# A change to a kernel

A Trainium2 kernel in raw Bass. Each change is traced through the code before it is run; then its result is given, and at the end why.

## The inputs

From the reference program:

~~~python
D_MODEL = 1024
BATCH = 1
SEQ = 256
DEPTH = 2
GRID_W = 64
CTX_LEN = 256
EPS = 1e-6
NEG_INF = -1e30
NA_HEADS = 8
NA_HEAD_DIM = 64
NA_WIDTH = NA_HEADS * NA_HEAD_DIM
NA_KH = 8
NA_KW = 16
SGU_GROUPS = 8
SGU_WIDTH = D_MODEL - NA_WIDTH
SGU_GROUP_DIM = SGU_WIDTH // SGU_GROUPS
SGU_CHUNK = 128
HYB_IN = 3 * NA_WIDTH + 2 * SGU_WIDTH
RET_HEADS = 8
RET_QK_DIM = D_MODEL // RET_HEADS
RET_V_DIM = 2 * RET_QK_DIM
RET_QK_WIDTH = RET_HEADS * RET_QK_DIM
RET_V_WIDTH = RET_HEADS * RET_V_DIM
RET_CHUNK = 128
RET_IN = 2 * RET_QK_WIDTH + 2 * RET_V_WIDTH
ROPE_BASE = 10000.0
D_FF = 2816
CONV_W = 3
N_EVEN = (DEPTH + 1) // 2
N_ODD = DEPTH // 2
N_META = 16
A_HEADS = 4
A_WIDTH = D_MODEL
A_HEAD_DIM = A_WIDTH // A_HEADS
A_CHUNK = 64
B_WIDTH = D_MODEL
B_BLOCKS = 8
B_BLOCK_DIM = B_WIDTH // B_BLOCKS
B_CONV = 4
LRU_C = 8.0
C_HEADS = D_MODEL // 128
C_QK_DIM = D_MODEL // (2 * C_HEADS)
C_V_DIM = 2 * C_QK_DIM
ROT_DIM = C_QK_DIM // 4
ROPE_THETA = 500000.0
Q_BLOCK = 128
def setup_inputs(seed=0):
    out = dict(first_inputs(seed))
    for name, value in second_inputs(seed + 1).items():
        if name != "x":
            out[name + "_2"] = value
    return out
def setup_inputs(seed=0):
    import zlib
    import numpy as np
    out = dict(_drawn_inputs(seed))
    spreads = {}
    factors = {'na_rpb': 21.572,
     'ffn_conv_b': 3.295,
     'lru_conv_b_2': 3.748,
     'lru_b_r_2': 64.0,
     'lru_b_i_2': 63.764,
     'c_lambda_2': 8.0,
     'c_subln_2': 3.688}
    for name, (base, spread) in spreads.items():
        noise = np.random.default_rng([zlib.crc32(name.encode()), seed]).standard_normal(out[name].shape)
        drawn = base * np.exp(spread * noise) if base else spread * noise
        out[name] = __import__('jax').numpy.asarray(drawn.astype(out[name].dtype))
    for name, factor in factors.items():
        out[name] = (out[name] * factor).astype(out[name].dtype)
    return out
~~~

## The kernel

This version passes the check below. Parts that the changes do not touch are left out, as marked.

~~~python
from contextlib import ExitStack
import math
import numpy as np
import concourse.bass as bass
from concourse import mybir
F32 = mybir.dt.float32
F32R = mybir.dt.float32r
ALU = mybir.AluOpType
ACT = mybir.ActivationFunctionType
AX = mybir.AxisListType
P = 128
D = 1024
DC = D // P
SEQ = 256
CTX = 256
META = 16
T1 = CTX + SEQ
T2 = META + SEQ
LAT = CTX
# ... lines 20 to 22 left out
FFH = 11
MLH = 16
# ... lines 25 to 29 left out
    at, n = {}, 0
# ... lines 31 to 36 left out
        at[name] = n
# ... lines 38 to 48 left out
PROJ = [
# ... lines 50 to 54 left out
    Proj("ffn0_in0", FFH, 8, 2, T1), Proj("ffn0_out0", 8, FFH, 1, T1),
    Proj("ffn0_in1", FFH, 8, 2, T1), Proj("ffn0_out1", 8, FFH, 1, T1),
    Proj("ret_k", 4, 8, 2, T1), Proj("ret_q", 4, 8, 2, SEQ), Proj("ret_v", 8, 8, 2, T1, kind="tok"),
    Proj("ret_g", 8, 8, 2, SEQ, kind="pair", freed_by="act"), Proj("ret_out", 8, 16, 1, SEQ),
    Proj("ffn1_in0", FFH, 8, 2, SEQ), Proj("ffn1_out0", 8, FFH, 1, SEQ),
    Proj("ffn1_in1", FFH, 8, 2, SEQ), Proj("ffn1_out1", 8, FFH, 1, SEQ),
# ... lines 61 to 63 left out
    Proj("mlp0_in0", 8, 8, 2, T2), Proj("mlp0_out0", 8, MLH, 1, T2),
    Proj("mlp0_in1", 8, 8, 2, T2), Proj("mlp0_out1", 8, MLH, 1, T2),
# ... lines 66 to 69 left out
    Proj("mlp1_in0", 8, 8, 2, SEQ), Proj("mlp1_out0", 8, MLH, 1, SEQ),
    Proj("mlp1_in1", 8, 8, 2, SEQ), Proj("mlp1_out1", 8, MLH, 1, SEQ),
# ... lines 72 to 74 left out
    half, before = {"act": 0, "dve": 0}, None
# ... lines 76 to 80 left out
        before = before if p.solo else None
# ... lines 82 to 119 left out
            for b in range(2):
                body(Step(p, i, first + b))
    for s in range(first + 2 * pairs, p.n):
        body(Step(p, None, s))
def stack_kernel(nc, t, out, layers):
    proj = _number(layers)
    ctx = ExitStack()
    with ctx:
        base = 16512
        def at(name, shape, offset, dt=F32):
            assert offset + 4 * int(np.prod(shape[1:])) <= 229344 - base, name
            return nc.alloc_sbuf_tensor_at(name, shape, dt, offset=base + offset)
        KB = 1024
        w_raw = at("w_raw", [P, 2, SLOT], 0)
        w_hi = at("w_hi", [P, 2, SLOT], 16 * KB, F32R)
        w_lo = at("w_lo", [P, 2, SLOT], 32 * KB, F32R)
        X = at("X", [P, DC, T1], 48 * KB)
        HB = 4352 * 4
        h0 = 64 * KB
        c0 = h0 + 2 * HB
        at_const = [c0]
        def const(name, shape):
            t = at(name, shape, at_const[0])
            at_const[0] += (4 * int(np.prod(shape[1:])) + 31) // 32 * 32
            return t
        vec = const("vec", [P, NVEC])
        ident = const("ident", [P, P])
        ones = const("ones", [P, P])
        swap_ret = const("swap_ret", [P, P])
        swap_c = const("swap_c", [P, P])
        head_sel = const("head_sel", [P, 4, P])
        one_row = const("one_row", [P, T2])
        rope_ret = const("rope_ret", [P, 2, SEQ])
        cvec = at("cvec", [P, DC, 62], at_const[0])
        rope_c = const("rope_c", [P, 2, T2])
        dist = const("dist", [P, SEQ])
# ... lines 156 to 166 stand in the diff
        sq = at("sq", [P, 2, T1], nt0 + 2 * KB)
        root = at("root", [P, T1], nt0 + 6 * KB)
        rstd = at("rstd", [P, T1], nt0 + 8 * KB)
        nt = at("nt", [P, 2, T1], nt0 + 10 * KB)
        n32 = at("n32", [P, 2, T1], nt0 + 14 * KB)
        ada_first = [at(f"ada_first{i}", [P, SLOT], o) for i, o in enumerate(
            (nt0 + 18 * KB, A + 50 * KB, A, A + 8 * KB, A + 16 * KB, A + 24 * KB, A + 34 * KB, A + 42 * KB))]
        ada_ring = at("ada_ring", [P, 2, SLOT], nt0 + 18 * KB)
        ada_rows = [at("ada_rows0", [P, 2, 256], A + 32 * KB), at("ada_rows1", [P, 1, 256], h0 + 16 * KB + 64)]
        sq2 = at("sq2", [P, 2, T2], A + 85 * KB)
        sq2_acc = at("sq2_acc", [P, T2], A + 88 * KB)
        root2 = at("root2", [P, T2], A + 90 * KB)
        rstd2 = at("rstd2", [P, T2], A + 92 * KB)
# ... lines 180 to 189 stand in the diff
        hid2 = at("hid2", [P, 2, 2, T2], A + 72 * KB)
        g_sb = at("g_sb", [P, 4, T1], A + 16 * KB)
        u_sb = at("u_sb", [P, 4, T1], A + 52 * KB)
        v_sb = at("v_sb", [P, 4, 512], A)
        k_sb = at("k_sb", [P, 4, T1], A + 24 * KB)
        q_sb = at("q_sb", [P, 4, T1], A + 32 * KB)
        rpb = at("rpb", [P, 8, 6, GRID_W], A + 40 * KB)
        sgu_w = at("sgu_w", [P, 8, P], A + 52 * KB)
        sgu_b = at("sgu_b", [P, 4, P], A + 56 * KB)
        gT = at("gT", [P, 4, 512], A + 62 * KB)
        sgu_x = at("sgu_x", [P, 512], A + 70 * KB)
        s_sb = at("s_sb", [P, 2, 2, T1], A + 8 * KB)
        pT = at("pT", [P, 2, 2, 4, SEQ], A + 60 * KB)
        SG_hi, SG_lo = at("SGhi", [P, 4, T1], A + 16 * KB, F32R), at("SGlo", [P, 4, T1], A + 52 * KB, F32R)
# ... lines 204 to 220 stand in the diff
        og = at("og", [P, 8, T2], A + 26 * KB)
        xb = at("xb", [P, 8, T2], A + 35 * KB)
        gate = at("gate", [P, 8, T2], A + 44 * KB)
        vT = at("vT", [P, 3, D], A + 53 * KB)
        l_t1 = at("l_t1", [P, 2, T2], A + 78 * KB - 256)
        IF = at("IF", [P, 12, T2], A + 65 * KB)
        c_mask = at("c_mask", [P, 2, T2], A + 80 * KB)
        lru_w = at("lru_w", [P, 2, 8, P], A + 84 * KB)
        m0, m1 = h0 + 8 * 4 * T2, h0 + HB + 8 * 4 * T2
        m_Dk = at("m_Dk", [P, 3, T2], m0)
        m_P = at("m_P", [P, 3, T2], m0 + 12 * T2)
        m_E = at("m_E", [P, T2], m0 + 24 * T2)
        m_ad = at("m_ad", [P, T2], m0 + 28 * T2)
        m_h = at("m_h", [P, 2, T2], m1)
        m_sqr = at("m_sqr", [P, 2, T2], m1 + 8 * T2)
        m_rt = at("m_rt", [P, 2, T2], m1 + 16 * T2)
        l_e2 = at("l_e2", [P, 2, T2], m1 + 24 * T2)
        cq = at("cq", [P, 8, T2], A)
        ck = at("ck", [P, 8, T2], A + 9 * KB)
        cvF = at("cvF", [P, 8, T2], A + 18 * KB)
        cvT = at("cvT", [P, 3, D], A + 27 * KB)
        c_sb = at("c_sb", [P, 3, 2, T2], A + 39 * KB)
        cP = at("cP", [P, 2, 3, SEQ], A + 46 * KB)
        c_rope = at("c_rope", [P, 2, 2, T2], A + 53 * KB)
        co = at("co", [P, 4, SEQ], A + 58 * KB)
        csq = at("csq", [P, 2, SEQ], A + 62 * KB)
        crt = at("crt", [P, 4, SEQ], A + 64 * KB)
        c_table = at("c_table", [P, 2, T2], A + 69 * KB)
        wk = ctx.enter_context(nc.psum_tensor("wk", [P, 4, 512], F32))
        acc = ctx.enter_context(nc.psum_tensor("acc", [P, 4, 512], F32))
        sems = {}
        def sem(name):
            sems[name] = ctx.enter_context(nc.semaphore(name))
            return sems[name]
        w_loaded = [sem("w_loaded0"), sem("w_loaded1")]
        hi_done, lo_done = sem("w_hi_done"), sem("w_lo_done")
# ... lines 257 to 296 left out
        def split_hi(act, st, halves=(0, 1)):
# ... lines 298 to 304 left out
            for i, (a, b) in enumerate(((0, q.cut), (q.cut, q.width))):
                if i in halves:
                    act.activation(w_hi[:, r, a:b], w_raw[:, r, a:b], ACT.Copy).then_inc(hi_done, 1)
# ... lines 308 to 317 left out
        def split_first(eng):
            q = layers[0]
            for i, (a, b) in enumerate(((0, q.cut), (q.cut, q.width))):
                if eng is nc.scalar:
                    eng.wait_ge(w_loaded[0], 16)
                    eng.activation(w_hi[:, 0, a:b], w_raw[:, 0, a:b], ACT.Copy).then_inc(hi_done, 1)
# ... lines 324 to 335 left out
        def project(pe, name, x_hi, x_lo, need=None, after=None, fill=None, ks=None):
            p = proj[name]
            if fill and not after:
                after = lambda s: None
            def slot(st):
                r = st.parity()
                if p.solo:
                    pass
                elif st.i is not None or st.s >= 2:
                    pe.wait_ge(freed[p.freed_by], p.freed0 + st.s - 1)
                elif p.bank_of[st.s]:
                    pe.wait_ge(freed[p.bank_of[st.s][0]], p.bank_of[st.s][1])
                order = [(c, k) for c in range(p.tiles) for k in range(p.K)]
                first = need is not None and st.i is None and st.b == 0
                last = p.K - 1
                if first:
                    order.sort(key=lambda ck: (ks or range(p.K)).index(ck[1]))
                    last = order[-1][1]
                for j, (c, k) in enumerate(order):
                    o = acc_tile(p, r, c)
                    if p.solo and k == 0 and c % (p.tiles // 2) == 0:
                        solo_bank(pe, p, st.s, c // (p.tiles // 2))
                    if c == 0:
                        if k in (0, p.half):
                            pe.wait_ge(lo_done, 2 * st.s + (2 * p.slot0 + (1 if k == 0 else 2)))
                        if first:
                            need(k)
                    if p.kind == "tok":
                        w = slice(k * 256, k * 256 + 256)
                        toks = slice(P * c, P * c + P)
                        pe.matmul(o, x_hi(k)[:, toks], w_hi[:, r, w], start=k == 0, stop=False)
                        pe.matmul(o, x_hi(k)[:, toks], w_lo[:, r, w], start=False, stop=False)
                        mm = pe.matmul(o, x_lo(k)[:, toks], w_hi[:, r, w], start=False, stop=k == last)
                    else:
                        w = slice((k * p.C + c) * P, (k * p.C + c + 1) * P)
                        pe.matmul(o, w_hi[:, r, w], x_hi(k), start=k == 0, stop=False)
                        pe.matmul(o, w_hi[:, r, w], x_lo(k), start=False, stop=False)
                        mm = pe.matmul(o, w_lo[:, r, w], x_hi(k), start=False, stop=k == last)
                    if k == last:
                        mm.then_inc(acc_ready, 1)
                    if fill:
                        fill(st.s, j)
            each_slot(pe, p, slot, peel=True, after=after)
# ... lines 379 to 438 left out
        def act_ada_pair(act, i):
# ... lines 440 to 442 left out
            act.activation(ada_rows[0][:, i % 2, :], wk[:, 1 + i % 2, 0:256], ACT.Copy).then_inc(ada_staged, 1)
        def act_ada(act, first, last):
            for s in range(first, last):
                n, a, b, _ = ada_group(s - ADA_FIRST)
                act.wait_ge(ada_used, s + 1)
                if s - ADA_FIRST == b - 1:
                    if n >= 1:
                        act.wait_ge(ada_done, ADA_PAIRS + n)
                    act.activation(ada_rows[1][:, 0, :], wk[:, 2, 0:256], ACT.Copy).then_inc(ada_staged, 1)
# ... lines 452 to 454 left out
        def pe_ada_first(pe):
            pe.wait_ge(s_cvec, 1)
            for i in range(ADA_PAIRS):
# ... lines 458 to 465 left out
                for c in range(2):
                    o = wk[:, 3, 0:32].rearrange("p (j x) -> p j x", j=2)[:, :, 4 * i + 2 * c:4 * i + 2 * c + 2]
                    mm = pe.matmul(o, ada_rows[0][:, i % 2, c * P:(c + 1) * P],
# ... lines 469 to 478 left out
        def pe_ada_close(pe, g):
# ... lines 480 to 483 left out
            for c in range(2):
                o = wk[:, 3, x:x + 4 * w].rearrange("p (j x) -> p j x", x=4)[:, :, 2 * c:2 * c + 2]
                mm = pe.matmul(o, ada_rows[1][:, 0, c * P:(c + 1) * P], V("pad", 0, 2 * w).rearrange("p (j s) -> p j s", s=2),
# ... lines 487 to 502 left out
        def dve_plain(dve, name, after=None):
# ... lines 504 to 548 left out
        NORMS = [(T1, 0, BOTH, ada_gain(0, 0), ada_shift(0, 0)), (T1, 0, BOTH, ada_gain(0, 2), ada_shift(0, 3)),
                 (T1, 0, BOTH, ada_gain(1, 0), ada_shift(1, 0)), (SEQ, LAT, ONLY, ada_gain(1, 2), ada_shift(1, 3))]
# ... lines 551 to 555 left out
        n32_ready, hhi_ready, h_ready = sem("norm_out_ready"), sem("h_hi_ready"), sem("h_ready")
# ... lines 557 to 572 left out
                p = proj[("ab_out1", "mlp0_out1", None, "mlp1_out1")[j - 5]]
                eng.wait_ge(freed["dve"], p.freed0 + c // p.C + 1)
            if j == 4:
                eng.wait_ge(s_meta, 5 * 16)
        def squares_of(j):
            return (sq4, None, root4) if j == 4 else (sq2, sq2_acc, root2)
        def pe_norm(pe, j, between=None):
            n = NORMS[j][0]
            for c in range(DC):
                pe.wait_ge(nsq_ready, DC * j + c + 1)
                pe.matmul(wk[:, 0, 0:n], ones[:, :], sq[:, c % 2, 0:n], start=c == 0, stop=c == DC - 1)\
                    .then_inc(nsq_used, 1)
                if between:
                    between(c)
        def act_norm(act, j, meanwhile=None, between=None):
            n, x0, groups, gain, shift = NORMS[j]
            if j == 0:
                act.wait_ge(s_vec, 16)
            for c in range(DC):
                x_ready_for(act, j, c)
                if c >= 2:
                    act.wait_ge(nsq_used, DC * j + c - 1)
                act.activation(sq[:, c % 2, 0:n], X[:, c, x0:x0 + n], ACT.Square).then_inc(nsq_ready, 1)
                if between:
                    between(c)
            act.wait_ge(nsq_used, DC * (j + 1))
            act.activation(root[:, 0:n], wk[:, 0, 0:n], ACT.Sqrt, bias=V("eps"), scale=1.0 / D).then_inc(root_ready, 1)
            if meanwhile:
                meanwhile()
            act.wait_ge(s_gain, (4, 6, 8, 9)[j])
            for c in range(DC):
                act.wait_ge(nt_ready, DC * j + c + 1)
                if c >= 2:
                    act.wait_ge(h_ready, DC * j + c - 1)
                for i, (s, a, b) in enumerate(groups):
                    kw = {} if shift is None else {"bias": shift(s, c)}
# ... lines 609 to 615 stand in the diff
            dve.reciprocal(rstd[:, 0:n], root[:, 0:n]).then_inc(rstd_ready, 1)
            if meanwhile:
                meanwhile()
# ... lines 619 to 625 stand in the diff
                    dve.wait_ge(n32_ready, DC * j + c - 1)
                dve.tensor_tensor(nt[:, c % 2, 0:n], X[:, c, x0:x0 + n], rstd[:, 0:n], ALU.mult).then_inc(nt_ready, 1)
                if c >= 1:
                    lo(c - 1)
            lo(DC - 1)
        WIDTH = {4: T2, 5: T2, 6: T2, 7: SEQ, FINAL: SEQ}
        def act_scaled(act, j, c):
            sq2, sq2_acc, root2 = squares_of(j)
            x_ready_for(act, j, c)
            act.wait_ge(nsq_used, DC * j + c - 1 if c >= 2 else DC * j)
            if j == FINAL:
                x = X[:, c, CTX:T1]
                act.activation(sq2[:, c % 2, 0:SEQ], x, ACT.Square).then_inc(nsq_ready, 1)
                act.activation(last[:, c, :], x, ACT.Identity, scale=NORMS[j][3](0, c)).then_inc(hhi_ready, 1)
                return
            n = WIDTH[j]
            x = X[:, c, T1 - n:T1]
            act.activation(sq2[:, c % 2, 0:n], x, ACT.Square).then_inc(nsq_ready, 1)
            act.activation(H_hi[T2][:, c, 0:n], x, ACT.Identity, scale=NORMS[j][3](0, c)).then_inc(hhi_ready, 1)
        def dve_scaled(dve, j, c):
            n = WIDTH[j]
            dve.wait_ge(hhi_ready, DC * j + c + 1)
            dve.scalar_tensor_tensor(H_lo[T2][:, c, 0:n], X[:, c, T1 - n:T1], NORMS[j][3](0, c),
                                     H_hi[T2][:, c, 0:n].bitcast(F32), ALU.mult, ALU.subtract).then_inc(h_ready, 1)
        def pool_square_sum(pool, j):
            sq2, sq2_acc, root2 = squares_of(j)
            n = WIDTH[j]
            for c in range(1, DC - 2):
                pool.wait_ge(nsq_ready, DC * j + c + 1)
                if c > 1:
                    pool.wait_ge(nsq_used, DC * j + c)
                pool.tensor_tensor(sq2_acc[:, 0:n], sq2[:, 0, 0:n] if c == 1 else sq2_acc[:, 0:n], sq2[:, c % 2, 0:n], ALU.add)\
                    .then_inc(nsq_used, 2 if c == 1 else 1)
        def pe_square_chunk(pe, j, c):
            sq2, sq2_acc, root2 = squares_of(j)
            n = WIDTH[j]
# ... lines 662 to 682 left out
        def final_norm(eng, by_pool):
            eng.wait_ge(rstd_ready, FINAL + 1)
            for c in range(DC):
                if (c in BY_POOL) == by_pool:
                    eng.wait_ge(hhi_ready, DC * FINAL + c + 1)
# ... lines 688 to 694 left out
        def act_first_norm(act):
            def hi(i):
                act.wait_ge(s_gain, i + 1)
                for c in (2 * i, 2 * i + 1):
# ... lines 699 to 702 left out
                    act.activation(n32[:, c % 2, a:b], nt[:, c % 2, a:b], ACT.Identity, scale=ada_gain(0, 0)(s, c),
                                   bias=ada_shift(0, 0)(s, c)).then_inc(n32_ctx, 1)
                for c in (2 * i, 2 * i + 1):
                    act.wait_ge(n32_ctx, c + 1)
                    act.wait_ge(n32_ready, c + 1)
                    act.activation(H_hi[T1][:, c, :], n32[:, c % 2, :], ACT.Copy).then_inc(hhi_ready, 1)
# ... lines 709 to 718 left out
            hi(0)
            act_ada_pair(act, 2)
            hi(1)
            split_first(act)
            act_ada_pair(act, 3)
            hi(2)
            hi(3)
        def dve_first_norm(dve):
# ... lines 727 to 741 left out
            for i in range(4):
                dve_mod_first(dve, i)
                dve.wait_ge(s_gain, i + 1)
                for c in (2 * i, 2 * i + 1):
                    dve.wait_ge(nt_ready, c + 1)
                    if c >= 2:
                        dve.wait_ge(hhi_ready, c - 1)
                    s, a, b = BOTH[1]
                    dve.tensor_scalar(n32[:, c % 2, a:b], nt[:, c % 2, a:b], ada_gain(0, 0)(s, c), ada_shift(0, 0)(s, c),
# ... lines 751 to 755 left out
                for c in (2 * i, 2 * i + 1):
                    dve.wait_ge(hhi_ready, c + 1)
                    dve.tensor_tensor(H_lo[T1][:, c, :], n32[:, c % 2, :], H_hi[T1][:, c, :].bitcast(F32),
# ... lines 759 to 761 left out
        def h_need(pe, j):
            return lambda k: pe.wait_ge(h_ready, DC * j + k + 1)
        RES = [(T1, 0, BOTH, (0, 1), "hyb_out"), (T1, 0, BOTH, (0, 3), "ffn0_out1"),
               (SEQ, LAT, ONLY, (1, 1), "ret_out"), (SEQ, LAT, ONLY, (1, 3), "ffn1_out1")]
# ... lines 766 to 849 left out
        def act_ffn_in(act, layer, half, after=None):
            p = proj[ffn_name(layer, half, "in")]
            n, f0 = p.T, (2 * layer + half) * FFH
            def slot(st):
                split_hi(act, st)
                f, r = st.s + f0, st.parity()
                for c in range(2):
# ... lines 857 to 859 left out
                    m = st.s + (22 * c + FFH * half)
# ... lines 861 to 866 left out
        def dve_ffn_in(dve, layer, half):
            p = proj[ffn_name(layer, half, "in")]
            n, f0 = p.T, (2 * layer + half) * FFH
            def seqs(ap, a, b):
                return ap.rearrange("p (q t) -> p q t", t=SEQ)[:, :, a:b]
            def slot(st):
                split_lo(dve, st)
                f, r = st.s + f0, st.parity()
                for c in range(2):
                    dve.wait_ge(conv_mid, 2 * f + c + 1)
                    o = cgu[:, r, c, 0:n]
                    w = Vd("conv_w", st.s + (22 * c + FFH * half + layer * 3 * 44))
                    dve.scalar_tensor_tensor(seqs(o, 1, SEQ), seqs(acc_tile(p, r, c), 0, SEQ - 1), w, seqs(o, 1, SEQ),
                                             ALU.mult, ALU.add).then_inc(conv_left, 1)
                for c in range(2):
                    dve.wait_ge(conv_left, 2 * f + c + 1)
                    o = cgu[:, r, c, 0:n]
                    w = Vd("conv_w", st.s + (22 * c + FFH * half + (layer * 3 + 2) * 44))
# ... lines 885 to 887 left out
        def pool_hidden(pool, p, f0, left, right, ready):
            n = p.T
            def slot(st):
                f, r = st.s + f0, st.parity()
                hi = F_hi[n][:, bass.ds(st.s, 1), :] if st.i is not None else F_hi[n][:, st.s, :]
                lo = F_lo[n][:, bass.ds(st.s, 1), :] if st.i is not None else F_lo[n][:, st.s, :]
                ready(st)
                pool.tensor_tensor(hid[:, r, 0:n], left(r), right(r), ALU.mult).then_inc(hid_mul, 1)
                pool.tensor_tensor(hi, left(r), right(r), ALU.mult).then_inc(hid_mul, 1)
                pool.wait_ge(hid_mul, 2 * f + 2)
                pool.tensor_tensor(lo, hid[:, r, 0:n], hi.bitcast(F32), ALU.subtract).then_inc(hid_done, 1)
            each_slot(pool, p, slot)
        def mid_count(half, st, c):
            return 4 * FFH + 3 * FFH * half + (3 * st + c if st else 1 + c)
        def act_ffn_in_alone(act, half):
            p = proj[ffn_name(1, half, "in")]
            n, f0 = p.T, (2 + half) * FFH
            def high(s):
                r = (p.slot0 + s) % 2
                act.wait_ge(hid_mul, 2 * FFH + f0 + s + 1)
                act.activation(F_hi[n][:, s, :], hid[:, r, 0:n], ACT.Copy).then_inc(conv_mid, 1)
            for s in range(p.n):
# ... lines 910 to 912 left out
                for c in range(2):
# ... lines 914 to 916 left out
                    m = s + (22 * c + FFH * half)
# ... lines 918 to 924 left out
        def dve_ffn_in_alone(dve, half):
            p = proj[ffn_name(1, half, "in")]
            n, f0 = p.T, (2 + half) * FFH
# ... lines 928 to 932 left out
            def low(s):
                r = (p.slot0 + s) % 2
                dve.wait_ge(conv_mid, mid_count(half, s + 1, 2) if s + 1 < p.n else 4 * FFH + 3 * FFH * (half + 1))
                dve.tensor_tensor(F_lo[n][:, s, :], hid[:, r, 0:n], F_hi[n][:, s, :].bitcast(F32), ALU.subtract).then_inc(hid_done, 1)
            for s in range(p.n):
# ... lines 938 to 942 left out
                for c in range(2):
                    dve.wait_ge(conv_mid, mid_count(half, s, c))
                    o = cgu[:, r, c, 0:n]
                    w = V("conv_w", s + (22 * c + FFH * half + 3 * 44))
                    dve.scalar_tensor_tensor(o[:, 1:SEQ], acc_tile(p, r, c)[:, 0:SEQ - 1], w, o[:, 1:SEQ],
                                             ALU.mult, ALU.add).then_inc(conv_left, 1)
                for c in range(2):
                    dve.wait_ge(conv_left, 2 * f + c + 1)
                    o = cgu[:, r, c, 0:n]
                    w = V("conv_w", s + (22 * c + FFH * half + 5 * 44))
# ... lines 953 to 958 left out
        def pool_ffn_in(pool, layer, half):
            p = proj[ffn_name(layer, half, "in")]
            f0 = (2 * layer + half) * FFH
# ... lines 962 to 965 left out
        def pe_ffn(pe, layer, half, j, after_in=None, after_out=None):
            n = proj[ffn_name(layer, half, "in")].T
            f0 = (2 * layer + half) * FFH
            project(pe, ffn_name(layer, half, "in"), lambda k: H_hi[n][:, k, :], lambda k: H_lo[n][:, k, :],
                    need=h_need(pe, j) if half == 0 else None, after=after_in)
            project(pe, ffn_name(layer, half, "out"), lambda k: F_hi[n][:, k, :], lambda k: F_lo[n][:, k, :],
                    need=lambda k: pe.wait_ge(hid_done, f0 + k + 1), after=after_out)
# ... lines 973 to 1003 left out
        def dve_copy_tokens(dve, name, dst, after=None):
# ... lines 1005 to 1014 left out
        def all_freed(eng, name):
            p = proj[name]
            eng.wait_ge(freed[p.freed_by], p.freed0 + p.n)
# ... lines 1018 to 1022 left out
        def pe_sgu_turn(pe, tt):
            if tt == 0:
                all_freed(pe, "hyb_g")
# ... lines 1026 to 1154 left out
        def pe_attn_scores(pe, i):
# ... lines 1156 to 1159 left out
            if tt == 0:
                all_freed(pe, f"hyb_qk{hp}")
# ... lines 1162 to 1175 left out
        def pe_attn_values(pe, g):
            hp, n = g // 2, keys_of(2 * g) // P
            all_freed(pe, f"hyb_v{g // 4}")
# ... lines 1179 to 1202 left out
        def act_attn_copy(act, i):
# ... lines 1204 to 1206 left out
            for hd in range(2):
                act.wait_ge(at_tr, 2 * i + hd + 1)
                act.activation(pT[:, g % 2, hd, 0:n, (i % 2) * P:(i % 2) * P + P],
                               wk[:, 2 * (i % 2) + hd, 0:n * P].rearrange("p (k q) -> p k q", q=P), ACT.Copy).then_inc(at_pt, 1)
        def act_attn_hi(act, g):
            act.wait_ge(at_o, g + 1)
            x = (g % 2) * CTX
            act.activation(AT_hi[:, g // 2, x:x + 256], acc[:, 2 + g % 2, 0:256], ACT.Copy).then_inc(at_hi, 1)
# ... lines 1215 to 1222 left out
        def act_hyb_rest(act):
# ... lines 1224 to 1227 left out
            for s in range(2):
                st = Step(p, None, s)
                split_hi(act, st)
                for c in range(2):
                    act_attn(act, 64 + 16 * s + 8 * c, 72 + 16 * s + 8 * c)
                    act.wait_ge(acc_ready, st.tile(c))
                    act.activation(u_sb[:, 2 * s + c, :], acc_tile(p, st.parity(), c), ACT.Copy)\
                        .then_inc(half_freed["act"] if c == 0 else freed["act"], 1)
        def act_hyb_tail(act):
            def gelu(c):
                if c == 0:
                    all_freed(act, "hyb_u")
                act.activation(u_sb[:, c, :], u_sb[:, c, :], ACT.Gelu_apprx_tanh).then_inc(sgu_gelu, 1)
            def hi(c):
                act.wait_ge(sgu_out, c + 1)
                act.activation(SG_hi[:, c, :], u_sb[:, c, :], ACT.Copy).then_inc(sgu_hi, 1)
            gelu(0)
            gelu(1)
            hi(0)
            gelu(2)
            hi(1)
            act_attn(act, 96, 102)
            gelu(3)
            hi(2)
            act_attn(act, 102, 110)
            hi(3)
# ... lines 1254 to 1311 left out
        def dve_hyb_tail(dve):
# ... lines 1313 to 1315 left out
            def lo(c):
# ... lines 1317 to 1321 left out
            lo(0)
            out(2)
            lo(1)
            out(3)
            lo(2)
            dve_attn(dve, 97, 110)
            lo(3)
# ... lines 1329 to 1354 left out
        def r_part(which, h, c):
            return rv_out[:, 2 * which + c, h * 256:h * 256 + 256]
        def rope_items():
            return [x for h in range(RH) for x in (rk[:, h, LAT:T1], rq[:, h, :])]
# ... lines 1359 to 1378 left out
        def pe_ret_scores(pe, h):
            if h == 0:
                all_freed(pe, "ret_v")
# ... lines 1382 to 1384 left out
            for kt in range(4):
                mm = pe.matmul(acc[:, 2 + kt // 2, (kt % 2) * 256:(kt % 2) * 256 + 256],
                               rk[:, h, kt * P:(kt + 1) * P], rq[:, h, :], start=True, stop=True)
            mm.then_inc(r_s, 1)
        def pe_ret_values(pe, h):
# ... lines 1390 to 1393 left out
            for c in range(2):
                for kt in range(4):
                    mm = pe.matmul(wk[:, h % 2, c * 256:(c + 1) * 256], rv[:, kt, h * 256 + c * P:h * 256 + (c + 1) * P],
                                   r_weights(h)[:, kt, :], start=kt == 0, stop=kt == 3)
            mm.then_inc(r_o, 1)
        def pe_ret_squares(pe, h):
# ... lines 1400 to 1402 left out
            for c in range(2):
                mm = pe.matmul(wk[:, 3, 0:256], ones[:, :], r_sq[:, c, :], start=c == 0, stop=c == 1)
# ... lines 1405 to 1412 left out
        def act_ret_decay(act, h):
# ... lines 1414 to 1421 left out
            d = r_dec[h % 2]
            act.activation(d[:, 0:2, :], r_ctx[:, :, :], ACT.Exp, scale=V("decay", h))
            act.activation(r_e[:, :, :], r_ctx[:, :, :], ACT.Exp, scale=tiny[:, NDEC + h:NDEC + h + 1],
# ... lines 1425 to 1427 left out
        def act_ret_square(act, h):
# ... lines 1429 to 1431 left out
            act.activation(r_sq[:, :, :], wk[:, h % 2, :].rearrange("p (c n) -> p c n", c=2), ACT.Square).then_inc(r_sqd, 1)
        def act_ret_root(act, h):
# ... lines 1434 to 1436 left out
            act.activation(r_rs[:, 0, :], wk[:, 3, 0:256], ACT.Sqrt, bias=V("eps"), scale=1.0 / 256).then_inc(r_root, 1)
        def act_ret_hi(act, h):
            act.wait_ge(r_mixed, 2 * h + 2)
            act.activation(rv_out[:, 0:2, h * 256:h * 256 + 256], ro[:, h, :, :], ACT.Copy).then_inc(r_hi, 1)
        def act_ret_g(act):
            p = proj["ret_g"]
            def slot(st):
# ... lines 1444 to 1454 left out
                act.activation(rg[:, 2 * h:2 * h + 2, :], acc[:, st.parity(), :].rearrange("p (c n) -> p c n", c=2),
# ... lines 1456 to 1462 left out
        def pool_ret(pool):
            for h in range(RH):
                d = r_dec[h % 2]
                pool.wait_ge(r_exp, h + 1)
                pool.tensor_tensor(d[:, 0:2, :], d[:, 0:2, :], r_e[:, :, :], ALU.add).then_inc(r_D, 1)
# ... lines 1468 to 1470 left out
        def dve_decays(dve):
# ... lines 1472 to 1474 left out
            for kt in range(2):
                dve.tensor_scalar(r_ctx[:, kt, :], dist[:, :], float(CTX - P * kt), None, ALU.add).then_inc(s_decay, 1)
                dve.tensor_scalar(r_dist[:, 0, kt, :], dist[:, :], float(-P * kt), 0.0, ALU.add, ALU.max).then_inc(s_dist, 1)
                dve.tensor_scalar(r_dist[:, 1, kt, :], dist[:, :], float(-P * kt), 0.0, ALU.add, ALU.min).then_inc(s_dist, 1)
        def dve_ret_arg(dve, h):
            d = r_dec[h % 2][:, 2:4, :]
            if h >= 2:
                dve.wait_ge(r_pt, h - 1)
            dve.tensor_scalar(d, r_dist[:, 0, :, :], V("decay", h), None, ALU.mult).then_inc(r_arg, 1)
            dve.wait_ge(r_arg, 2 * h + 1)
            dve.scalar_tensor_tensor(d, r_dist[:, 1, :, :], tiny[:, NDEC + h:NDEC + h + 1], d, ALU.mult, ALU.add)\
                .then_inc(r_arg, 1)
        def dve_ret_weights(dve, h):
# ... lines 1488 to 1491 left out
            dve.scalar_tensor_tensor(r_weights(h), acc[:, 2:4, :].rearrange("p b (k n) -> p (b k) n", k=2), P ** -0.5,
                                     r_dec[h % 2][:, :, :], ALU.mult, ALU.mult).then_inc(r_pt, 1)
        def dve_ret_normed(dve, h):
            dve.wait_ge(r_root, h + 1)
            dve.reciprocal(r_rs[:, 1, :], r_rs[:, 0, :]).then_inc(r_nrm, 1)
            dve.wait_ge(r_nrm, 3 * h + 1)
            for c in range(2):
                dve.tensor_tensor(ro[:, h, c, :], wk[:, h % 2, c * 256:c * 256 + 256], r_rs[:, 1, :], ALU.mult).then_inc(r_nrm, 1)
            dve.wait_ge(freed["act"], proj["ret_g"].freed0 + h + 1)
            for c in range(2):
                dve.wait_ge(r_nrm, 3 * h + 2 + c)
                dve.scalar_tensor_tensor(ro[:, h, c, :], ro[:, h, c, :], V("gn_g", 2 * h + c), rg[:, 2 * h + c, :],
                                         ALU.mult, ALU.mult).then_inc(r_mixed, 1)
        def dve_ret_lo(dve, h):
            dve.wait_ge(r_hi, h + 1)
            dve.tensor_tensor(rv_out[:, 2:4, h * 256:h * 256 + 256], ro[:, h, :, :],
                              rv_out[:, 0:2, h * 256:h * 256 + 256].bitcast(F32), ALU.subtract).then_inc(r_lo, 1)
# ... lines 1509 to 1516 left out
        def dve_ret_values(dve):
            p = proj["ret_v"]
            def slot(st):
# ... lines 1520 to 1529 left out
                for c in range(4):
                    ins = dve.tensor_scalar(rv[:, c, st.s * 256:st.s * 256 + 256], acc[:, b + c // 2, (c % 2) * 256:(c % 2) * 256 + 256],
                                            tiny[:, V_MEAN + c:V_MEAN + c + 1], None, ALU.add)
                ins.then_inc(freed["dve"], 1)
            each_slot(dve, p, slot, after=lambda s: dve_rope(dve, rope_items(), [2 * s, 2 * s + 1], SEQ, rope_ret, r_rope, 0))
        V_SUM, V_MEAN = 88, 92
        def act_mlp_in(act, layer, half):
            p = proj[f"mlp{layer}_in{half}"]
            g0 = (2 * layer + half) * p.n
            def squares(s):
# ... lines 1540 to 1545 left out
                act.activation(F_hi[T2][:, m:m + 2, 0:p.T], x, ACT.Square).then_inc(mh_mul, 1)
# ... lines 1547 to 1553 left out
        def dve_mlp_in(dve, layer, half):
            p = proj[f"mlp{layer}_in{half}"]
            g0 = (2 * layer + half) * p.n
            def low(s):
                r, m = (p.slot0 + s) % 2, 2 * s
                dve.wait_ge(mh_mul, 2 * (g0 + s + 1))
                for c in range(2):
                    dve.tensor_tensor(F_lo[T2][:, m + c, 0:p.T], hid2[:, r, c, 0:p.T], F_hi[T2][:, m + c, 0:p.T].bitcast(F32),
# ... lines 1562 to 1578 left out
        def dve_add(dve, name, after=None, meanwhile={}, scaled=None):
# ... lines 1580 to 1615 left out
        def pe_mlp(pe, layer, j):
            for half in range(2):
                g0 = (2 * layer + half) * MLH
                n = (T2, SEQ)[layer]
                project(pe, f"mlp{layer}_in{half}", lambda k: H_hi[T2][:, k, 0:n], lambda k: H_lo[T2][:, k, 0:n],
                        need=h_need(pe, j) if half == 0 else None, fill=square_sum_at(pe, j) if half == 0 else None)
                project(pe, f"mlp{layer}_out{half}", lambda k: F_hi[T2][:, k, 0:n], lambda k: F_lo[T2][:, k, 0:n],
                        need=lambda k: pe.wait_ge(mh_done, g0 + k + 1))
        def load_second(pool):
            pool.wait_ge(h_ready, 4 * DC)
            pool.dma_start(X[:, :, X2:LAT], t["meta"]).then_inc(s_meta, 16)
# ... lines 1627 to 1713 left out
        def act_turn_values(act, vT, g0, banks, turns, which=range(6)):
            for i in which:
                (t0, n), half = TILES2[i // 2], i % 2
                act.wait_ge(s_vt, g0 + i + 1)
                act.activation(vT[0:n, i // 2, half * 512:half * 512 + 512], banks[0:n, 4 - turns + i % turns, :],
                               ACT.Copy).then_inc(s_vtc, 1)
# ... lines 1720 to 1732 left out
        def pe_mlstm_scores(pe, h):
            if h == 0:
# ... lines 1735 to 1737 left out
                all_freed(pe, "ab_qk")
# ... lines 1739 to 1797 left out
        def act_mlstm_hi(act, h):
            act.wait_ge(m_out, 2 * h + 2)
            act.activation(AB_hi[:, 2 * h:2 * h + 2, :], m_h[:, :, :], ACT.Copy).then_inc(m_hi, 1)
# ... lines 1801 to 1945 left out
        def act_lru(act):
            def gelu():
                all_freed(act, "ab_gate")
# ... lines 1949 to 1952 left out
            for i in range(4):
                act.wait_ge(l_h, 3 * i + 3)
                act.activation(H_hi[T2][:, 8 + 2 * i:10 + 2 * i, :], XC[:, 2 * i:2 * i + 2, :], ACT.Copy).then_inc(l_hi, 1)
        def lru_conv(dve, j):
            if j == 0:
                all_freed(dve, "ab_xb")
# ... lines 1959 to 1982 left out
        def dve_lru(dve, link):
# ... lines 1984 to 1993 left out
            def low(i):
                dve.wait_ge(l_hi, i + 1)
                dve.tensor_tensor(H_lo[T2][:, 8 + 2 * i:10 + 2 * i, :], XC[:, 2 * i:2 * i + 2, :],
                                  H_hi[T2][:, 8 + 2 * i:10 + 2 * i, :].bitcast(F32), ALU.subtract).then_inc(l_lo, 1)
# ... lines 1998 to 2006 left out
        CU, C_FIRST, C_OUT = 2 * CH, 12, 12
# ... lines 2008 to 2024 left out
        def pe_c_rope(pe, i):
            p = proj[f"c_qk{i // 2}"]
            if i == 0:
                all_freed(pe, "mlp0_out1")
            if i % 2 == 0:
                pe.wait_ge(half_freed["act"], p.halves[0])
            else:
                all_freed(pe, p.name)
# ... lines 2033 to 2037 left out
        def pe_c_turn(pe, h):
# ... lines 2039 to 2042 left out
            else:
                all_freed(pe, p.name)
# ... lines 2045 to 2112 left out
        def pe_c_stage(pe, x_hi, x_lo):
            for s in range(C_OUT):
                project(pe, C_SLOTS[s], x_hi, x_lo, need=h_need(pe, 6) if s == 0 else None, fill=lambda _, j, s=s: pe_c(pe, s, j, 16))
            project(pe, "c_outa", lambda k: H_hi[T2][:, 8 + k, 0:SEQ], lambda k: H_lo[T2][:, 8 + k, 0:SEQ],
                    need=lambda k: pe.wait_ge(c_lo, k + 1), fill=lambda s, j: pe_c(pe, C_OUT + s, j, 8))
            all_freed(pe, "c_outa")
            pe.wait_ge(c_root, CH - 1)
            project(pe, "c_outb", lambda k: H_hi[T2][:, 12 + k, 0:SEQ], lambda k: H_lo[T2][:, 12 + k, 0:SEQ],
                    need=lambda k: pe.wait_ge(c_lo, k + 5))
        def act_c_evict(act, s, c):
# ... lines 2123 to 2125 left out
            ins = act.activation((ck if c else cq)[:, h, :], acc_tile(st.p, 0, c), ACT.Copy)
            ins.then_inc(freed["act"] if c else half_freed["act"], 1)
        def act_c_turned(act, h):
            act.wait_ge(s_vt, 6 + h + 1)
            act.activation(cvT[0:META, 0, h * P:(h + 1) * P], acc[0:META, 2, 0:P], ACT.Copy)
            act.activation(cvT[:, 1:3, h * P:(h + 1) * P], acc[:, 2, P:3 * P].rearrange("p (k n) -> p k n", k=2), ACT.Copy)\
# ... lines 2132 to 2142 left out
        def act_c_copy(act, w):
# ... lines 2144 to 2148 left out
            act.activation(cP[0:META, h % 2, 0, a:b], wk[0:META, 2, 0:P], ACT.Copy)
            act.activation(cP[:, h % 2, 1:2 + qt, a:b], wk[:, 2, P:(2 + qt) * P].rearrange("p (k n) -> p k n", n=P), ACT.Copy)\
                .then_inc(c_pt, 1)
        def act_c_square(act, h):
# ... lines 2153 to 2157 left out
            act.activation(co[:, h % 4, :], V_BANK[h % 2][:, 0:SEQ], ACT.Copy).then_inc(c_sq, 1)
# ... lines 2159 to 2164 left out
        def act_c_hi(act, h):
            act.wait_ge(c_fin, 2 * h + 2)
            act.activation(H_hi[T2][:, 8 + h, 0:SEQ], co[:, h % 4, :], ACT.Copy).then_inc(c_hi, 1)
# ... lines 2168 to 2280 left out
        def dve_c_lo(dve, h):
            dve.wait_ge(c_hi, h + 1)
            dve.tensor_tensor(H_lo[T2][:, 8 + h, 0:SEQ], co[:, h % 4, :], H_hi[T2][:, 8 + h, 0:SEQ].bitcast(F32),
# ... lines 2284 to 2403 left out
        def store_out(sp):
            mine = 0
            for c in [c for c in range(DC) if c not in BY_POOL] + list(BY_POOL):
                if c in BY_POOL:
                    sp.wait_ge(mh_done, 4 * MLH + BY_POOL.index(c) + 1)
# ... lines 2409 to 2422 left out
        def _(act):
# ... lines 2424 to 2440 left out
            act_plain(act, "ret_k")
            act_plain(act, "ret_q")
            act_ret_decay(act, 0)
            act_plain(act, "ret_v")
# ... lines 2445 to 2466 left out
        def _(dve):
# ... lines 2468 to 2480 left out
            dve_copy(dve, "ret_k", rk)
            dve_copy(dve, "ret_q", rq)
# ... lines 2483 to 2520 left out
            load_second(pool)
            pool_ffn(pool, 1, 3)
            pool_mlstm(pool)
            pool_square_sum(pool, 5)
            pool_square_sum(pool, 6)
            pool_square_sum(pool, 7)
            pool_square_sum(pool, FINAL)
            final_norm(pool, True)
        @block.tensor
        def _(pe):
            pe_first_norm(pe)
            pe_ada_first(pe)
            hyb = (lambda k: H_hi[T1][:, k, :], lambda k: H_lo[T1][:, k, :])
            project(pe, "hyb_g", *hyb, need=h_need(pe, 0))
            project(pe, "hyb_qk0", *hyb, fill=lambda s, j: pe_sgu(pe, j))
            project(pe, "hyb_v0", *hyb, fill=lambda s, j: pe_sgu(pe, 16 + j // 2) if j % 2 else None)
            project(pe, "hyb_qk1", *hyb, fill=lambda s, j: pe_attn(pe, j))
            project(pe, "hyb_qk2", *hyb, fill=lambda s, j: pe_attn(pe, 16 + j))
            project(pe, "hyb_v1", *hyb, fill=lambda s, j: pe_attn(pe, 32 + j // 2) if j % 2 else None)
            project(pe, "hyb_qk3", *hyb, fill=lambda s, j: pe_attn(pe, 48 + j))
            project(pe, "hyb_u", *hyb, fill=lambda s, j: pe_attn(pe, 64 + 16 * s + j))
            all_freed(pe, "hyb_u")
            project(pe, "hyb_out", lambda k: AT_hi[:, k, :] if k < 4 else SG_hi[:, k - 4, :],
                    lambda k: AT_lo[:, k, :] if k < 4 else SG_lo[:, k - 4, :], need=hyb_need(pe),
                    ks=(0, 1, 2, 4, 5, 6, 7, 3), fill=lambda s, j: pe_hyb_out(pe, s, j))
            for g in (0, 1):
                pe_ada(pe, ADA_OUT + g)
            pe_residual(pe, 0)
            for g in (2, 3):
                pe_ada(pe, ADA_OUT + g)
            pe_norm(pe, 1, between=lambda c: pe_ada(pe, ADA_OUT + 4 + c // 2) if c in (1, 3, 5) else None)
            for g in (7, 8):
                pe_ada(pe, ADA_OUT + g)
            pe_ffn_halves(pe, 0, 1)
            pe_norm(pe, 2, between=lambda c: pe_ada(pe, ADA_LATE + 4 + c // 2) if c in (1, 3, 5) else None)
# ... lines 2556 to 2562 stand in the diff
            project(pe, "ret_v", *hyb, after=lambda s: (all_freed(pe, "ret_q") if s == 0 else None,
                                                        pe_rope(pe, rope_items(), [2 * s, 2 * s + 1], SEQ, swap_ret, 0)))
            project(pe, "ret_g", *ret, fill=lambda s, j: pe_ret(pe, s, j))
            pe_ret_squares(pe, RH - 1)
            all_freed(pe, "ret_g")
            project(pe, "ret_out", lambda k: r_part(0, k // 2, k % 2), lambda k: r_part(1, k // 2, k % 2),
                    need=lambda k: pe.wait_ge(r_lo, k // 2 + 1))
            pe_residual(pe, 2)
            pe_norm(pe, 3)
            pe_ffn_halves(pe, 1, 3)
            second = (lambda k: H_hi[T2][:, k, :], lambda k: H_lo[T2][:, k, :])
            project(pe, "ab_if", *second, need=h_need(pe, 4), fill=lambda s, j: pe_square_chunk(pe, 4, j // 2) if j % 2 else None)
            project(pe, "ab_qk", *second)
            project(pe, "ab_v", *second)
            project(pe, "ab_xb", *second, after=lambda s: (pe_gate_columns(pe) if s == 0 else None,
                                                          all_freed(pe, "ab_v") if s == 0 else None,
                                                          pe_turn_values(pe, vF, 0, wk, 2, TURNS[s])))
            project(pe, "ab_o", *second, fill=lambda s, j: pe_mlstm(pe, s, j))
            project(pe, "ab_gate", *second, fill=lambda s, j: pe_mlstm(pe, 4 + s, j), after=lambda s: pe_lru(pe) if s == 0 else None)
            project(pe, "ab_out0", lambda k: AB_hi[:, k, :], lambda k: AB_lo[:, k, :],
                    need=lambda k: pe.wait_ge(m_lo, k // 2 + 1))
            project(pe, "ab_out1", lambda k: H_hi[T2][:, 8 + k, :], lambda k: H_lo[T2][:, 8 + k, :],
                    need=lambda k: pe.wait_ge(l_lo, k // 2 + 1))
            pe_mlp(pe, 0, 5)
            pe_c_stage(pe, *second)
            pe_mlp(pe, 1, 7)
            pe_square_sum(pe, FINAL)
def _slots(w, cols=256):
    rows, m = w.shape
    return np.ascontiguousarray(w.reshape(rows // P, P, m // cols, cols).transpose(2, 1, 0, 3)
                                .reshape(m // cols, P, rows // P * cols))
def _chunks(v):
    return np.ascontiguousarray(v.reshape(-1, P).T)
def _packed(a):
    cols = np.zeros((P, NVEC), np.float32)
    def put(name, block):
        cols[:block.shape[0], VEC[name]:VEC[name] + block.shape[1]] = block
    both = np.stack([a["c"][0], a["c_ctx"]])
    put("c", both.reshape(2, DC, P).transpose(2, 1, 0).reshape(P, 2 * DC))
    for name, v in [("norm_g", a["norm_g"]), ("ada_b", a["ada_b"]), ("conv_w", a["ffn_conv_w"]), ("conv_b", a["ffn_conv_b"]),
# ... lines 2603 to 2644 left out
def _weights(a):
# ... lines 2646 to 2654 left out
    hyb = a["hyb_w_in"][0]
    for hp in range(4):
        w[f"hyb_qk{hp}"] = _slots(np.concatenate([hyb[:, x + hp * P:x + (hp + 1) * P] for x in (0, 512)], 1))
    for i in range(2):
        w[f"hyb_v{i}"] = _slots(hyb[:, 1024 + 256 * i:1280 + 256 * i])
    w["hyb_u"], w["hyb_g"] = _slots(hyb[:, 1536:2048]), _slots(hyb[:, 2048:2560])
    w["hyb_out"] = _slots(a["hyb_w_out"][0])
    ret = a["ret_w_in"][0]
    for name, x, y in [("q", 0, 1024), ("k", 1024, 2048), ("v", 2048, 4096), ("g", 4096, 6144)]:
        w["ret_" + name] = _slots(ret[:, x:y])
# ... lines 2665 to 2692 left out
    at = np.arange(8)[None, None, :, None, None] * 465 + rows * 31 + cols
# ... lines 2694 to 2706 left out
~~~

## The check

Each version is built for the chip and then run in the instruction-level simulator with its race detector on. The run must end, and the outputs must be finite and agree with the reference within bounds. A version can fail by a data race, a semaphore race, a deadlock, NaN or inf, wrong values, a read of memory that it has not written, or a refusal by the build. The simulator fills memory that was never written with NaN and refuses most reads of bytes that still belong to an earlier tile.

## Change 1, to the kernel above

~~~diff
--- before.py
+++ after.py
@@ -156,11 +156,12 @@
         mod = const("mod", [P, 2, 48, 2])
         gains = const("gains", [P, 2, 4, 2, DC])
         tiny = const("tiny", [P, 96])
-        A = (at_const[0] + 127) // 128 * 128 + 64
-        H_hi = {T1: at("Hhi512", [P, DC, T1], h0 + 64, F32R), SEQ: at("Hhi256", [P, 16, SEQ], h0 + 64, F32R),
+        A = (at_const[0] + 255) // 256 * 256
+        H_hi = {T1: at("Hhi512", [P, DC, T1], h0, F32R), SEQ: at("Hhi256", [P, DC, SEQ], h0 + 64, F32R),
                 T2: at("Hhi272", [P, 16, T2], h0, F32R)}
-        H_lo = {T1: at("Hlo512", [P, DC, T1], h0 + HB + 64, F32R), SEQ: at("Hlo256", [P, 16, SEQ], h0 + HB + 64, F32R),
+        H_lo = {T1: at("Hlo512", [P, DC, T1], h0 + HB + 0, F32R), SEQ: at("Hlo256", [P, DC, SEQ], h0 + HB + 64, F32R),
                 T2: at("Hlo272", [P, 16, T2], h0 + HB, F32R)}
+        R_hi, R_lo = at("Rhi", [P, DC, T1], h0 + 64, F32R), at("Rlo", [P, DC, T1], h0 + HB + 64, F32R)
         Y = at("Y", [P, DC, T1], A)
         nt0 = A + 60 * KB - 256
         sq_acc = at("sq_acc", [P, T1], nt0 + 12 * KB)
@@ -180,10 +181,10 @@
         sq4 = at("sq4", [P, 2, T2], A + 53 * KB)
         root4 = at("root4", [P, T2], A + 58 * KB)
         last = at("last", [P, DC, SEQ], h0)
-        F_hi = {T1: at("Fhi512", [P, FFH, T1], A + 16 * KB, F32R), SEQ: at("Fhi256", [P, FFH, SEQ], A + 16 * KB, F32R),
-                T2: at("Fhi272", [P, MLH, T2], A + 16 * KB, F32R)}
-        F_lo = {T1: at("Flo512", [P, FFH, T1], A + 38 * KB, F32R), SEQ: at("Flo256", [P, FFH, SEQ], A + 38 * KB, F32R),
-                T2: at("Flo272", [P, MLH, T2], A + 38 * KB, F32R)}
+        F_hi = {T1: at("Fhi512", [P, FFH, T1], A + 16 * KB, F32R), SEQ: at("Fhi256", [P, FFH, SEQ], A + 16 * KB + 64, F32R),
+                T2: at("Fhi272", [P, MLH, 288], A + 16 * KB + 64, F32R)}
+        F_lo = {T1: at("Flo512", [P, FFH, T1], A + 38 * KB, F32R), SEQ: at("Flo256", [P, FFH, SEQ], A + 38 * KB + 64, F32R),
+                T2: at("Flo272", [P, MLH, 288], A + 38 * KB + 64, F32R)}
         cgu = at("cgu", [P, 2, 2, T1], A + 60 * KB)
         sg = at("sg", [P, 2, T1], A + 68 * KB)
         hid = at("hid", [P, 2, T1], A + 72 * KB)
@@ -204,17 +205,17 @@
         AT_hi, AT_lo = at("AThi", [P, 4, T1], A + 32 * KB, F32R), at("ATlo", [P, 4, T1], A + 24 * KB, F32R)
         rk = at("rk", [P, 8, T1], A)
         ro = at("ro", [P, 8, 2, SEQ], A)
-        rv = at("rv", [P, 4, 2048], A + 16 * KB)
-        rv_out = at("rv_out", [P, 4, 2048], A + 16 * KB, F32R)
-        r_ctx = at("r_ctx", [P, 2, SEQ], A + 88 * KB)
-        rq = at("rq", [P, 8, SEQ], A + 48 * KB)
-        rg = at("rg", [P, 16, SEQ], A + 56 * KB)
-        r_dist = at("r_dist", [P, 2, 2, SEQ], A + 72 * KB)
-        r_dec = [at(f"r_dec{i}", [P, 4, SEQ], A + (76 + 4 * i) * KB) for i in range(2)]
-        r_rope = at("r_rope", [P, 2, 2, SEQ], A + 80 * KB)
-        r_e = at("r_e", [P, 2, SEQ], A + 84 * KB)
-        r_rs = at("r_rs", [P, 2, SEQ], A + 86 * KB)
-        r_sq = at("r_sq", [P, 2, SEQ], A + 90 * KB)
+        rv = at("rv", [P, 4, 2048], A + 16 * KB + 64)
+        rv_out = at("rv_out", [P, 4, 2048], A + 16 * KB + 64, F32R)
+        r_ctx = at("r_ctx", [P, 2, SEQ], A + 88 * KB + 64)
+        rq = at("rq", [P, 8, SEQ], A + 48 * KB + 64)
+        rg = at("rg", [P, 16, SEQ], A + 56 * KB + 64)
+        r_dist = at("r_dist", [P, 2, 2, SEQ], A + 72 * KB + 64)
+        r_dec = [at(f"r_dec{i}", [P, 4, SEQ], A + (76 + 4 * i) * KB + 64) for i in range(2)]
+        r_rope = at("r_rope", [P, 2, 2, SEQ], A + 80 * KB + 64)
+        r_e = at("r_e", [P, 2, SEQ], A + 84 * KB + 64)
+        r_rs = at("r_rs", [P, 2, SEQ], A + 86 * KB + 64)
+        r_sq = at("r_sq", [P, 2, SEQ], A + 90 * KB + 64)
         qk = at("qk", [P, 16, T2], A)
         AB_hi, AB_lo = at("ABhi", [P, 8, T2], A, F32R), at("ABlo", [P, 8, T2], A + 8 * 4 * T2, F32R)
         vF = at("vF", [P, 8, T2], A + 17 * KB)
@@ -609,7 +610,8 @@
                     ins = act.activation(n32[:, c % 2, a:b], nt[:, c % 2, a:b], ACT.Identity, scale=gain(s, c), **kw)
                 ins.then_inc(n32_ready, 1)
                 act.wait_ge(n32_ready, DC * j + c + 1)
-                act.activation(H_hi[n][:, c, 0:n], n32[:, c % 2, 0:n], ACT.Copy).then_inc(hhi_ready, 1)
+                hi = R_hi if j == 2 else H_hi[n]
+                act.activation(hi[:, c, 0:n], n32[:, c % 2, 0:n], ACT.Copy).then_inc(hhi_ready, 1)
         def dve_norm(dve, j, meanwhile=None):
             n, x0, groups, gain, shift = NORMS[j]
             dve.wait_ge(root_ready, j + 1)
@@ -619,7 +621,8 @@
             dve.wait_ge(rstd_ready, j + 1)
             def lo(c):
                 dve.wait_ge(hhi_ready, DC * j + c + 1)
-                dve.tensor_tensor(H_lo[n][:, c, 0:n], n32[:, c % 2, 0:n], H_hi[n][:, c, 0:n].bitcast(F32),
+                hi, lo = (R_hi, R_lo) if j == 2 else (H_hi[n], H_lo[n])
+                dve.tensor_tensor(lo[:, c, 0:n], n32[:, c % 2, 0:n], hi[:, c, 0:n].bitcast(F32),
                                   ALU.subtract).then_inc(h_ready, 1)
             for c in range(DC):
                 if c >= 2:
@@ -2556,7 +2559,7 @@
             for g in (7, 8):
                 pe_ada(pe, ADA_LATE + g)
             pe_ada_close(pe, ADA_RING)
-            ret = (lambda k: H_hi[T1][:, k, LAT:T1], lambda k: H_lo[T1][:, k, LAT:T1])
+            ret = (lambda k: R_hi[:, k, LAT:T1], lambda k: R_lo[:, k, LAT:T1])
             project(pe, "ret_k", *hyb, need=h_need(pe, 2))
             pe.wait_ge(s_mod, 9)
             project(pe, "ret_q", *ret)
~~~

### Trace

**Step 1. The diff, hunk by hunk.**
- Hunk 1: `A` is rounded to 256 instead of 128 plus 64. `H_hi[T1]` moves from `h0 + 64` to `h0`, and `H_lo[T1]` from `h0 + HB + 64` to `h0 + HB`. The SEQ views shrink from 16 to 8 chunks and keep `+ 64`. New views `R_hi`, `R_lo` are `[P, DC, T1]` at the old offsets.
- Hunk 2: SEQ and T2 views of `F_hi`/`F_lo` gain 64 bytes; T2 rows widen from 272 to 288.
- Hunk 3: `rv`, `rv_out`, `r_ctx`, `rq`, `rg`, `r_dist`, `r_dec`, `r_rope`, `r_e`, `r_rs`, `r_sq` gain 64 bytes; `rk` and `ro` do not.
- Hunk 4: `act_norm` writes `R_hi` when `j == 2`.
- Hunk 5: `dve_norm`'s `lo(c)` writes `R_lo` and reads `R_hi` when `j == 2`.
- Hunk 6: the `ret` lambdas read `R_hi`, `R_lo`. No semaphore or PSUM bank changes.

**Step 2. Space.** The new end of `r_sq` is A + 90 KB + 64 + 2048 = A + 92 KB + 64. `rstd2` ends at A + 92 KB + 1088, which is higher, so only the move of `A` affects the limit, by under 256 bytes. `NVEC` is in left-out lines, so the total cannot be formed.

**Step 3. The 8-chunk SEQ views.** Is chunk 8 or above read through `H_hi[SEQ]`? `pe_ffn` reads `H_hi[n][:, k, :]` with K = 8, so k is 0 to 7. Later uses of chunks 8 to 15 name `H_hi[T2]`. The printed lines stay in range.

**Step 4. The F views.** A T2 view occupies 16 × 288 × 4 = 18432 bytes, that is 18 KB. `F_hi[T2]` spans A + 16 KB + 64 to A + 34 KB + 64; `F_lo[T2]` spans A + 38 KB + 64 to A + 56 KB + 64. They do not meet, and `hid2` starts at A + 72 KB. Printed accesses slice `0:p.T` or `0:n`, so columns 272 to 287 are not read. `F_lo[SEQ]` ends at A + 49 KB + 64, below `sq4` at 53 KB.

**Step 5. The retention views.** `rk` ends at A + 16 KB and `rv` starts 64 bytes later. `rv` ends at 48 KB + 64, where `rq` starts; `rq` ends at 56 KB + 64, where `rg` starts; `rg` ends at 72 KB + 64, where `r_dist` starts; that ends at 76 KB + 64, where `r_dec0` starts. `r_dec1` and `r_rope` both start at 80 KB + 64, sharing as before. `ro` is 16 KB at A and stays clear of `rv_out`. The group moves together, so its internal layout holds.

**Step 6. Name binding in hunk 5.** Does `hi, lo = ...` inside `def lo(c)` break the function? It makes `lo` local to one call. The outer `lo(c - 1)` resolves in `dve_norm`, where the function is unchanged. The operands are SBUF fp32 and F32R with equal shapes, legal for VectorE.

**Step 7. Who reads the result of norm 2?** The writes at `j == 2` are `hi[:, c, 0:n]` and `lo[:, c, 0:n]`, n = 512, into R. Chunk c of `R_hi` is at h0 + 64 + 2048c. The PE program defines `hyb = (lambda k: H_hi[T1][:, k, :], lambda k: H_lo[T1][:, k, :])` before the first projection. Hunk 6 prints the whole range down to `ret_q`, and `hyb` is not rebound there. The next lines are `project(pe, "ret_k", *hyb, need=h_need(pe, 2))` and later `project(pe, "ret_v", *hyb, ...)`. Both still read `H_hi[T1]`, now at h0 + 2048k.

Trip k = 0: the read covers h0 to h0 + 2048. The first 64 bytes are `H_hi[T1][:, 0, 0:16]`, last named as an output in norm 1. The remaining 1984 bytes are R chunk 0, tokens 0 to 495. Column t of the operand holds token t − 16.
Trip k = 3: columns 0 to 15 are the last 16 tokens of R chunk 2, a different feature chunk; the others are chunk 3 shifted by 16.
Trip k = 7: likewise, and tokens 496 to 511 of chunk 7 are never read by `ret_k` or `ret_v`.
The lo operand shifts identically. The matmuls therefore yield finite keys and values for the wrong tokens.

**Step 8. Do the other users compensate?** `ret_q` and `ret_g` use `R_hi[:, k, LAT:T1]`, the correct tokens. `rk[:, h, LAT:T1]` is rotated by `rope_items` at unshifted positions, and the scores use `rk[:, h, kt * P:(kt + 1) * P]` against unshifted `r_dec`. Nothing shifts K and V back. Decay and rotary position are bound to column index, so a 16-token displacement changes the result well beyond rounding.

**Step 9. Is the shifted read a race or an unwritten read?** `h_need(pe, 2)` waits for `h_ready >= 16 + k + 1`. `lo(c)` increments after `R_lo` chunk c, having waited on `hhi_ready` for `R_hi` chunk c. A read at k touches R chunks k − 1 and k, both covered by that count. The leading 64 bytes were written through `H_hi[T1]`/`H_lo[T1]` in norm 1. Printed waits order these reads and the bytes hold finite data.

**Step 10. Neighbours of the moved `H_lo[T1]`.** `ada_rows1` is `[P, 1, 256]` at h0 + 16448, ending at h0 + 17472. HB is 17408. Formerly `H_lo[T1]` began exactly at h0 + 17472; now it begins at h0 + 17408, so `ada_rows[1][:, 0, 240:256]` and `H_lo[T1][:, 0, 0:16]` are the same 64 bytes. `R_lo` still starts clear of it at 17472, and `R_hi` ends at 16448.

Does the overlap bite? `act_ada` writes `ada_rows[1]`, `pe_ada_close` reads it, and `pe_ada` for groups `ADA_OUT + 4` to `ADA_OUT + 8` runs inside and after `pe_norm(pe, 1)`. DVE's `lo(0)` of norm 1 writes those bytes after `hhi_ready >= 9`. The `act_ada` call sites and the body of `pe_ada` are left out. A row awaiting its closing matmul could be damaged in order, giving wrong modulation; an unordered access would be a race. The printed lines do not settle which.

**Step 11. Weighing.** Step 7 is certain on every schedule: K and V of the retention layer come from operands displaced by 16 tokens. The alias of step 10 is a real new overlap earlier in time, and a data race there is the main alternative, but its ordering rests on unseen lines. No build refusal or hang follows from the printed code. The forecast is finite, wrong outputs.

Verdict before the run: it gives wrong values (chance of passing: 3 in 100).

### Result

The version read memory that it had not written, or went out of bounds.

~~~text
RuntimeError: Attempt to read data for sbuf tensor Hlo512_70 (id: 27) accessed memory that's potentially conflicting with
  - ada_rows1_92 (line 131, 
~~~

## Trying a fix

Step 10 found the named alias: `Hlo512_70` starts at h0 + 17408, inside `ada_rows1_92` (line 131), which ends at h0 + 17472. The 960 bytes between `R_hi` and h0 + HB cannot hold that row, so `H_lo[T1]` must start higher. Step 7's `hyb` reads need the R views.

~~~diff
--- before.py
+++ after.py
@@ -160,5 +160,5 @@
         H_hi = {T1: at("Hhi512", [P, DC, T1], h0, F32R), SEQ: at("Hhi256", [P, DC, SEQ], h0 + 64, F32R),
                 T2: at("Hhi272", [P, 16, T2], h0, F32R)}
-        H_lo = {T1: at("Hlo512", [P, DC, T1], h0 + HB + 0, F32R), SEQ: at("Hlo256", [P, DC, SEQ], h0 + HB + 64, F32R),
+        H_lo = {T1: at("Hlo512", [P, DC, T1], h0 + HB + 64, F32R), SEQ: at("Hlo256", [P, DC, SEQ], h0 + HB + 64, F32R),
                 T2: at("Hlo272", [P, 16, T2], h0 + HB, F32R)}
         R_hi, R_lo = at("Rhi", [P, DC, T1], h0 + 64, F32R), at("Rlo", [P, DC, T1], h0 + HB + 64, F32R)
@@ -2561,8 +2561,9 @@
             pe_ada_close(pe, ADA_RING)
             ret = (lambda k: R_hi[:, k, LAT:T1], lambda k: R_lo[:, k, LAT:T1])
-            project(pe, "ret_k", *hyb, need=h_need(pe, 2))
+            ret_all = (lambda k: R_hi[:, k, :], lambda k: R_lo[:, k, :])
+            project(pe, "ret_k", *ret_all, need=h_need(pe, 2))
             pe.wait_ge(s_mod, 9)
             project(pe, "ret_q", *ret)
-            project(pe, "ret_v", *hyb, after=lambda s: (all_freed(pe, "ret_q") if s == 0 else None,
+            project(pe, "ret_v", *ret_all, after=lambda s: (all_freed(pe, "ret_q") if s == 0 else None,
                                                         pe_rope(pe, rope_items(), [2 * s, 2 * s + 1], SEQ, swap_ret, 0)))
             project(pe, "ret_g", *ret, fill=lambda s, j: pe_ret(pe, s, j))
~~~

`H_hi[T1]` then ends at h0 + 16384, `ada_rows1` fills 16448 to 17472, and `H_lo[T1]` begins at 17472, so all three are disjoint. `ret_k` and `ret_v` read what norm 2 writes, under the same `h_ready` counts. No semaphore or space total changes. The remaining risk is a left-out user of the old views, or a neighbour of the moved retention and T2 views that the first stop hid. Chance of passing: 77 in 100.

The patched version passed the check.

The run confirms that the patched layout and reads pass together; neither edit was run alone, and the patched version was not run on a chip. The patch cures the fault without added order. It gives up the 64-byte move of `H_lo[T1]`; `H_hi[T1]` stays at `h0`. The text above the patch says "`H_lo[T1]` must start higher", which is too strong: `ada_rows1` could instead be placed in other free space, though the printed lines establish none.

## Why change 1 failed

The rule comes from the check: it refuses most reads of bytes that another tensor has taken. Before the change the low view began exactly where the ada row ended, so neither could take the other's bytes. The change moved the view down over the row's last 64 bytes, and the message names this pair.

The second fault has its own rule: a reader has to use the addresses that its producer writes. Before the change `act_norm`, `dve_norm` and `hyb` all named the T1 views. After it, norm 2 writes the R views while `hyb` still names the T1 views. The first run stopped at the refused read, so it did not show this fault.

A chip would be harmed too, if the row is written between `lo(0)` and the read: the addresses are physical, so 16 columns of chunk 0 of the low view would hold values of the ada row.

The trace in hindsight. Step 10 found the right 64 bytes but left the failure as either altered values or a race, and step 11 ranked it below the retention fault. Neither tested the overlap against the check's stated refusal. The printed `pe_norm(pe, 1, ...)`, then `for g in (7, 8)`, then `pe_ffn_halves(pe, 0, 1)` put ada work between the norm and the first FFN read, well before `ret_k`. With `act_ada` call sites left out, that made a refused read likely to be met first.

Step 9 credits the leading 64 bytes to norm 1, though on the low side `ada_rows1` has likely taken them since. Finite data there does not make the read legal to the check. It also treats reading R's bytes through `H_hi[T1]` as harmless; the same ownership rule would likely refuse that. Step 11's forecast of finite outputs rests on this and was wrong.

The second fault, in step 7, was real in the code. The patched version reads `R_hi` and `R_lo` through `ret_all` at `ret_k` and `ret_v`.

To carry over. When a hand-placed view moves by a few bytes, recompute its overlap with the buffers on both sides, and check that every reader names the view that its producer writes; if a second name takes shared bytes before a read through the first, forecast the checker's refusal ahead of wrong values.
